# A change to a kernel

A Trainium2 kernel in raw Bass. Each change is traced through the code before it is run; then its result is given, and at the end why.

## The inputs

From the reference program:

~~~python
D_MODEL = 1024
BATCH = 1
SEQ = 512
DEPTH = 1
GRID_W = 64
CTX_LEN = 256
D_MIX = D_MODEL
RET_HEADS = 4
RET_WIDTH = D_MIX // 2
RET_DK = RET_WIDTH // RET_HEADS
RET_DV = RET_WIDTH // RET_HEADS
GLA_HEADS = 4
GLA_WIDTH = D_MIX - RET_WIDTH
GLA_DV = GLA_WIDTH // GLA_HEADS
GLA_DK = GLA_DV // 2
GLA_RANK = 16
GLA_GATE_NORM = 16.0
CHUNK = 64
ROPE_BASE = 10000.0
N_KEYS = 128
N_EXPERTS = N_KEYS * N_KEYS
PEER_HEADS = 8
PEER_TOPK = 16
PEER_DQ = 256
PEER_BLOCK = 128
N_MOD = 6
EPS = 1e-6
IN_SIZES = (RET_WIDTH, RET_WIDTH, RET_WIDTH, RET_WIDTH,
            GLA_HEADS * GLA_DK, GLA_HEADS * GLA_DK, GLA_WIDTH, GLA_WIDTH,
            GLA_RANK, GLA_RANK)
IN_COLS = sum(IN_SIZES)
F32 = jnp.float32
PLE_DIM = 256
D_MIX_2 = D_MODEL
CONV_WIDTH = D_MIX_2 // 2
CONV_HEADS = 8
POOL_WIDTH = D_MIX_2 - CONV_WIDTH
POOL_WINDOWS = (2, 4, 8, 16)
POOL_GROUP = POOL_WIDTH // len(POOL_WINDOWS)
IN_PROJ_WIDTH = 3 * CONV_WIDTH + POOL_WIDTH
CONV_K = 3
PEER_QDIM = 256
def setup_inputs(seed=0):
    out = dict(first_inputs(seed))
    for name, value in second_inputs(seed + 1).items():
        if name != "x":
            out[name + "_2"] = value
    return out
def setup_inputs(seed=0):
    import zlib
    import numpy as np
    out = dict(_drawn_inputs(seed))
    spreads = {}
    factors = {'norm1_w': 2.829,
     'gla_gk_bias_f': 3.721,
     'gla_gk_bias_b': 3.542,
     'g_ple_2': 7.811,
     'norm2_w': 2.708}
    for name, (base, spread) in spreads.items():
        noise = np.random.default_rng([zlib.crc32(name.encode()), seed]).standard_normal(out[name].shape)
        drawn = base * np.exp(spread * noise) if base else spread * noise
        out[name] = __import__('jax').numpy.asarray(drawn.astype(out[name].dtype))
    for name, factor in factors.items():
        out[name] = (out[name] * factor).astype(out[name].dtype)
    return out
~~~

## The kernel

This version passes the check below. Parts that the changes do not touch are left out, as marked.

~~~python
import numpy as np
from contextlib import ExitStack
import concourse.bass as bass
from concourse import mybir
P = 128
F32 = mybir.dt.float32
U32 = mybir.dt.uint32
ALU = mybir.AluOpType
ACT = mybir.ActivationFunctionType
AX_X = mybir.AxisListType.X
D = 1024
KT = D // P
L = 512
TT = L // P
# ... lines 15 to 25 left out
CW = 512
RING = 3
FWD, BWD = 0, 1
PH = 8
TOPK = 16
NKEYS = 128
PQ = PH * 2 * P
# ... lines 33 to 62 left out
CHUNK_LAST_JOB.update({("w_mod", CW * i): ("mod", i) for i in range(4)})
CHUNK_LAST_JOB.update({("w_mod", CW * i): ("modT", i) for i in range(6, 10)})
SUMMED_CHUNKS = (6, 7, 8, 9, 4, 5, 10, 11)
for _n in range(2):
    CHUNK_LAST_JOB.update({("w_mod", CW * (4 + _n)): ("g1", _n), ("w_mod", CW * (10 + _n)): ("g2", _n),
# ... lines 68 to 95 left out
STATS = ([("n1", t) for t in range(TT)] + [("nf", t) for t in range(TT - 1)] + [("gm", t) for t in range(TT - 1)]
         + [("nf", TT - 1), ("gm", TT - 1)] + [("gf", t) for t in range(TT)] + [("gp", t) for t in range(TT)]
         + [("fin", t) for t in range(TT)])
DIAGS = [s for s in STATS if s[0] not in ("nf", "fin")]
# ... lines 100 to 102 left out
        self.bank, self.before, self.turn, self.last_in = [], [], 0, {}
    def add(self, name, who, bank=None):
        if bank is None:
            bank, self.turn = self.turn, (self.turn + 1) % 8
        self.bank.append(bank)
        self.before.append(self.last_in.get(bank))
        self.last_in[bank] = len(self.names)
        self.names.append(name)
        self.who.append(who)
        self.total[who] += 1
        self.rank.append(self.total[who])
# ... lines 114 to 117 left out
def plan_jobs():
    jobs = PsumJobs()
    def tile(name, t, banks=(None, None), engines="AD"):
        for half, (who, bank) in enumerate(zip(engines, banks)):
            jobs.add(("nt", name, t, half), who, bank)
# ... lines 123 to 193 left out
            jobs.add(("kT", keys, g), "A")
        if keys == 0:
            jobs.add(("g2", 1), "D")
        jobs.add((name, 1, 0), "D")
        tile(norm, 0)
        jobs.add((name, 1, 1), "D", 6)
        for t in (2, 3):
            for n in range(2):
                jobs.add((name, t, n), "D", 2 + n)
            tile(norm, t - 1, (6, 7), "AD" if t == 2 else "AA")
        tile(norm, 3, (2, 3), "AA")
    project_and_normalise("wo", 0, "n1")
    for t in range(TT):
        tile("gm", t, (6, 7) if t < TT - 1 else (0, 1))
    for j in range(4):
        jobs.add(("cc", j), "A", 4 + 2 * j if j < 2 else None)
        jobs.add(("cv", j), "D", 5 + 2 * j if j < 2 else None)
    for g in range(4):
        jobs.add(("pu", g), "A")
    for j in range(4):
        jobs.add(("cb", j), "D")
    for g in range(4):
        jobs.add(("py", g), "A")
# ... lines 217 to 230 stand in the diff
    with ExitStack() as ctx:
        def sb(name, shape, dt=F32):
            return ctx.enter_context(nc.sbuf_tensor(name, shape, dt))
        def sem(name):
            return ctx.enter_context(nc.semaphore(name))
        X = sb("X", [P, TT, D])
        hT = sb("hT", [P, KT, L])
        ring = sb("ring", [P, RING * KT * CW])
        const = sb("const", [P, N_CONST])
        row_a = sb("row_a", [P, D])
        row_b = sb("row_b", [P, D])
        cols = sb("cols", [P, N_VEC])
        silu = sb("silu", [P, KT, 2])
        mod = sb("mod", [P, 6 * KT, 2])
        gain = sb("gain", [P, 3, KT])
        stat = sb("stat", [P, 4, TT + TC])
        tstat = sb("tstat", [P, 4, TT])
        hstat = sb("hstat", [P, 4, 2 * TT * HEADS])
        lg = sb("lg", [P, 4, 8])
        chunk_dec = sb("chunk_dec", [P, 4, TT])
        SCR = 25600
        scr = sb("scr", [P, SCR])
        banks = ctx.enter_context(nc.psum_tensor("banks", [P, 8 * 512], F32))
# ... lines 254 to 302 left out
        mod_rows = at(row_b, 0, 2, CW)[0:2]
# ... lines 304 to 306 left out
        w_q = at(scr, 8192, KT, PQ)
# ... lines 308 to 320 left out
        neg_max = at(scr, o + 80, 1)
        exp_s = at(scr, o + 96, TOPK)
        exp_sum = at(scr, o + 112, 1)
        exp_inv = at(scr, o + 113, 1)
        gate = at(scr, o + 128, 2, TOPK)
        picked = at(scr, o + 160, 2, TOPK)
        idx_f = at(scr, o + 192, TOPK)
        dots = at(scr, o + 208, 2, TOPK)
        gelu = at(scr, o + 240, 2, TOPK)
        weight = at(scr, o + 272, 2, TOPK)
        tile_diag = at(scr, o + 384, 3, P)
        key_i = sb("key_i", [P, 2, TOPK], U32)
        pos_i = sb("pos_i", [P, TOPK], U32)
        pos_ab = sb("pos_ab", [P, 2, TOPK], U32)
        idx = sb("idx", [P, IDX_SLOTS, TOPK], U32)
        mix = at(scr, 4096, KT, L)
        w_in_2 = w_q
        z_pad = [at(scr, 514 * i, 514) for i in range(2)]
        u_pad = [at(scr, 1028 + 528 * i, 528) for i in range(2)]
        win = [at(scr, 2084 + 528 * i, 528) for i in range(2)]
        c_gate = at(const, C_COS, 2, L)
        inv_cnt = at(const, C_AHEAD, 4, L)
        pool_w = at(scr, 24576, 4, P)
# ... lines 344 to 350 stand in the diff
        emptied = {"A": sem("act_emptied"), "D": sem("dve_emptied")}
        ident_in, const_in, vec_in, x_in, ctx_in, lg_in = sem("ident_in"), sem("const_in"), sem("vec_in"), sem("x_in"), sem("ctx_in"), sem("lg_in")
        lr_in, row_a_in, row_b_in = sem("lr_in"), sem("row_a_in"), sem("row_b_in")
        gap_zeroed = sem("gap_zeroed")
        chunk_in = [sem(f"chunk_in{i}") for i in range(RING)]
        w_q_in, w_mix_in, w_proj_in, inv_in, pool_w_in, p_in, out_done = (sem("w_q_in"), sem("w_mix_in"), sem("w_proj_in"), sem("inv_in"), sem("pool_w_in"), sem("p_in"),
                                                     sem("out_done"))
        silu_done, mod_step, mod_sum, gains_done, keys_in = sem("silu_done"), sem("mod_step"), sem("mod_sum"), sem("gains_done"), sem("keys_in")
        sumsq, meansq, root, rstd, rows_scaled = sem("sumsq"), sem("meansq"), sem("root"), sem("rstd"), sem("rows_scaled")
        t_sq, t_mean, t_root, t_rstd, t_diag = sem("t_sq"), sem("t_mean"), sem("t_root"), sem("t_rstd"), sem("t_diag")
        x_new = sem("x_new")
        rotating, roped = sem("rotating"), sem("roped")
        lg_act, lg_step = sem("lg_act"), sem("lg_step")
        exps, mask_step = sem("exps"), sem("mask_step")
        ones_set = sem("ones_set")
        la_abs, la_exp, la_ln, la_done = sem("la_abs"), sem("la_exp"), sem("la_ln"), sem("la_done")
        rg_silu = sem("rg_silu")
        g_sub, g_exp, g_mul, kc_mul = sem("g_sub"), sem("g_exp"), sem("g_mul"), sem("kc_mul")
        state_half, p_masked = sem("state_half"), sem("p_masked")
        head_step, head_root, y_step, y_done = sem("head_step"), sem("head_root"), sem("y_step"), sem("y_done")
        wo_mul = sem("wo_mul")
        pads_zeroed, conv_step, pool_step, pooled = sem("pads_zeroed"), sem("conv_step"), sem("pool_step"), sem("pooled")
        ple_mul, out_ready = sem("ple_mul"), sem("out_ready")
# ... lines 374 to 378 left out
        q_done, q_copied, s_done, s_copied = sem("q_done"), sem("q_copied"), sem("s_done"), sem("s_copied")
# ... lines 380 to 387 left out
        def full(eng, *name):
            n = jobs.number(*name)
            eng.wait_ge(bank_ready, n + 1)
            return psum[jobs.bank[n]]
        def empty(eng, *name):
            n = jobs.number(*name)
            eng.wait_ge(emptied[jobs.who[n]], jobs.rank[n])
        def all_empty(eng, *last):
            for w, n in jobs.upto(jobs.number(*last) + 1).items():
                eng.wait_ge(emptied[w], n)
# ... lines 398 to 404 left out
        def _(sp):
            wide = {"w_mod": a["w_mod"][0], "w_in": a["w_in"][0], "w_out": a["w_out"][0],
                    "w_o_2": a["w_o_2"][0]}
            def load_chunk(n):
                name, c0 = CHUNKS[n]
                if n >= RING:
                    chunk_read(sp, n - RING)
                s = chunk_in[n % RING]
                if name in wide:
                    sp.dma_start(chunk(n), wide[name].rearrange("(k p) n -> p k n", p=P)[:, :, c0:c0 + CW]).then_inc(s, 16)
                else:
                    raw = at(ring, (n % RING) * KT * CW, 2 * PH, P)
                    sp.dma_start(raw, a["sub_keys_2"][0].rearrange("h s n d -> n (h s) d")).then_inc(s, 16)
            for name, rows in VEC:
# ... lines 419 to 421 left out
                sp.dma_start(vrows[VEC_AT[name]:VEC_AT[name] + rows, :],
                             flat.rearrange("(r p) -> r p", p=P)).then_inc(vec_in, 16)
            sp.dma_start(ident, consts[:, C_IDENT:C_IDENT + P]).then_inc(ident_in, 16)
            for n in range(RING):
                load_chunk(n)
            sp.dma_start(X[:, :, :], a["x"][0].rearrange("(t p) d -> p t d", p=P)).then_inc(x_in, 16)
            sp.dma_start(xc, a["ctx"][0].rearrange("(t p) d -> p t d", p=P)).then_inc(ctx_in, 16)
            sp.dma_start(lg[:, 0, 0:4], a["ret_decay_f"][0].partition_broadcast(P)).then_inc(lg_in, 16)
            sp.dma_start(lg[:, 0, 4:8], a["ret_decay_b"][0].partition_broadcast(P)).then_inc(lg_in, 16)
            load_chunk(3)
            sp.dma_start(const[:, P:], consts[:, P:]).then_inc(const_in, 16)
            load_chunk(4)
            sp.wait_ge(gap_zeroed, 2)
            for d in (FWD, BWD):
                sp.dma_start(w_lr[:, :, 32 * d:32 * d + RANK],
                             a["w_in"][0].rearrange("(k p) n -> p k n", p=P)[:, :, W_LR + RANK * d:W_LR + RANK * (d + 1)]
                             ).then_inc(lr_in, 16)
                up, bias = (a["gla_gk_up_f"], a["gla_gk_bias_f"]) if d == FWD else (a["gla_gk_up_b"], a["gla_gk_bias_b"])
                sp.dma_start(gk_up[32 * d:32 * d + RANK, 256 * d:256 * (d + 1)], up[0]).then_inc(lr_in, 16)
                sp.dma_start(gk_up[32 * d + RANK:32 * d + RANK + 1, 256 * d:256 * (d + 1)], bias).then_inc(lr_in, 16)
            for n in (5, 6, 8, 7):
                load_chunk(n)
            for n in range(9, chunk_number("w_in", W_RG) + 1):
                load_chunk(n)
            sp.wait_ge(head_step, 2 * TT)
            sp.dma_start(row_a[:, :], a["b_mod"][0, 2 * D:3 * D].partition_broadcast(P)).then_inc(row_a_in, 16)
            sp.dma_start(row_b[:, :], a["b_mod"][0, 5 * D:6 * D].partition_broadcast(P)).then_inc(row_b_in, 16)
            for n in range(chunk_number("w_mod", CW * 5), chunk_number("w_out") + 1):
                load_chunk(n)
            load_chunk(chunk_number("w_out", CW))
            load_chunk(chunk_number("w_mod", CW * 11))
            full(sp, "yT", KT - 1)
            sp.dma_start(raw_keys[:, :, 0, :], a["peer_k1"][0].rearrange("h n d -> n h d")).then_inc(keys_in, 16)
            sp.dma_start(raw_keys[:, :, 1, :], a["peer_k2"][0].rearrange("h n d -> n h d")).then_inc(keys_in, 16)
# ... lines 456 to 467 stand in the diff
                load_chunk(n)
# ... lines 469 to 477 stand in the diff
                sp.dma_start(out[0, t * P:(t + 1) * P, :], X[:, t, :]).then_inc(out_done, 16)
            sp.wait_ge(out_done, 16 * TT)
        @block.gpsimd
        def _(pool):
            nc.gpsimd.memset(w_lr[:, :, :], 0.0).then_inc(gap_zeroed, 1)
            nc.gpsimd.memset(gk_up, 0.0).then_inc(gap_zeroed, 1)
            def sum_chunks(which):
                for c in which:
                    n, i = chunk_number("w_mod", CW * c), SUMMED_CHUNKS.index(c)
                    pool.wait_ge(chunk_in[n % RING], 16 * (n // RING + 1))
                    w = chunk(n)
                    nc.gpsimd.tensor_tensor(w, w, silu[:, :, 0:1].to_broadcast([P, KT, CW]), ALU.mult).then_inc(mod_step, 1)
                    for step, half in enumerate((4, 2, 1)):
                        pool.wait_ge(mod_step, 3 * i + step + 1)
                        nc.gpsimd.tensor_tensor(w[:, 0:half, :], w[:, 0:half, :], w[:, half:2 * half, :], ALU.add
                                                ).then_inc(mod_step if half > 1 else mod_sum, 1)
            pool.wait_ge(silu_done, 1)
            sum_chunks(SUMMED_CHUNKS[:6])
            for h in range(HEADS):
                for d in (FWD, BWD):
                    empty(pool, "gs", h, d)
                    v = g_p[2 * h + d]
                    sign = 1 if d == FWD else -1
# ... lines 501 to 503 left out
            def gathers(layer, table_u, table_v, last_projection):
# ... lines 505 to 527 left out
                full(pool, *last_projection)
# ... lines 529 to 538 left out
        def _(pe):
# ... lines 540 to 553 left out
            def tile_rows(name, t):
                i = DIAGS.index((name, t))
                pe.wait_ge(t_diag, i + 1)
                for half in range(2):
                    o = begin("nt", name, t, half)
                    for k in range(4):
                        c0 = (4 * half + k) * P
                        last = mm(o[:, k * P:(k + 1) * P], X[:, t, c0:c0 + P], tile_diag[:, i % 3, :], 0, 1)
                    last.then_inc(bank_ready, 1)
# ... lines 563 to 773 left out
            def peer(layer, raw_keys, name, w, norm, beside):
                def scores(n, h, first=False):
                    q, s = psum[4 + h % 2][:, 0:2 * P], psum[4 + h % 2][:, 2 * P:4 * P]
                    if not first:
                        pe.wait_ge(s_copied, n - 1)
                    for half in range(2):
                        for k in range(KT):
                            c0 = (2 * h + half) * P
                            last = mm(q[:, half * P:(half + 1) * P], w_q[:, k, c0:c0 + P], x_cur[:, k, :], k, KT)
                    last.then_inc(q_done, 1)
# ... lines 784 to 822 left out
                tile_rows(norm, 0)
                all_empty(pe, "nt", norm, 0, 1)
                pe.wait_ge(w_q_in, 16 * (2 * layer + 1))
                pe.wait_ge(x_cur_set, layer * TT + 1)
                scores(layer * TT * PH, 0, first=True)
                block_rows()
                scores(layer * TT * PH + 1, 1, first=True)
                project(name, 1, w, (1,))
                for t in (2, 3):
                    project(name, t, w)
                    tile_rows(norm, t - 1)
                tile_rows(norm, 3)
                all_empty(pe, "nt", norm, 3, 1)
                with pe.Fori(0, TT - 1) as b:
                    token_block(b + layer * TT, True)
                token_block(TT - 1 + layer * TT, False, beside)
            w = [use_chunk("w_out", CW * n) for n in range(2)]
            empty(pe, "yT", KT - 2)
            empty(pe, "yT", KT - 1)
            def mix_products(o, c0, tokens):
                for k in range(KT):
                    last = mm(o[:, tokens], w_in_2[:, k, c0:c0 + P], hT[:, k, tokens], k, KT)
                return last
            def mix_cols(name, j, c0):
# ... lines 847 to 853 stand in the diff
                empty(pe, "nt", "gm", TT - 2, 0)
                empty(pe, "nt", "gm", TT - 2, 1)
                for name, j, c0 in which:
                    mix_products(psum[jobs.bank[jobs.number(name, j)]], c0, early)
            beside = {2 + t: (lambda t=t: tile_rows("gm", t)) for t in range(TT - 1)}
            beside[PH - 3] = lambda: early_products(begun[:2])
            beside[PH - 1] = lambda: early_products(begun[2:])
            peer(0, raw_keys.rearrange("p h s d -> p (h s) d"), "wo", w, "n1", beside)
            tile_rows("gm", TT - 1)
            all_empty(pe, "nt", "gm", TT - 1, 1)
            for name, j, c0 in begun:
# ... lines 865 to 877 stand in the diff
                pe.wait_ge(pooled, g + 1)
                mm(o[:, :], pool_w[:, g, :], mix[:, 4 + g, :], 0, 1).then_inc(bank_ready, 1)
            empty(pe, "cb", 3)
            empty(pe, "py", 3)
            w = [use_chunk("w_o_2", CW * n) for n in range(2)]
            def p_cols():
                pe.wait_ge(p_in, 16)
                for k in range(2):
                    o = begin("pT", k)
# ... lines 887 to 921 stand in the diff
                o = full(act, *name)
                n = int(np.prod(dst.shape[1:]))
                src = o[0:dst.shape[0], 0:n]
                if len(dst.shape) == 3:
                    src = src.rearrange("p (a b) -> p a b", b=dst.shape[2])
                return nc.scalar.activation(dst, src, ACT.Copy, scale=scale)
            def squares(tiles):
                for t, (rows, junk) in enumerate(tiles):
                    act.wait_ge(x_in if t < TT else ctx_in, 16)
                    nc.scalar.activation(junk, rows, ACT.Square, accum_out=stat[:, 0, t:t + 1]).then_inc(sumsq, 1)
                act.wait_ge(meansq, 1)
                nc.scalar.activation(stat[:, 2, :], stat[:, 1, :], ACT.Sqrt).then_inc(root, 1)
            def tile_square(name, t):
                nc.scalar.activation(hT[:, :, t * P:(t + 1) * P], X[:, t, :].rearrange("p (k d) -> p k d", d=P), ACT.Square,
                                     accum_out=tstat[:, 0, t:t + 1]).then_inc(t_sq, 1)
            def tile_root(name, t):
                act.wait_ge(t_mean, STATS.index((name, t)) + 1)
                nc.scalar.activation(tstat[:, 2, t:t + 1], tstat[:, 1, t:t + 1], ACT.Sqrt).then_inc(t_root, 1)
            def tile_out(name, t, gains, shifts):
                for half in range(2):
                    if jobs.who[jobs.number("nt", name, t, half)] == "A":
                        o = full(act, "nt", name, t, half)
                        for j in range(4):
                            k = 4 * half + j
                            ins = nc.scalar.activation(hT[:, k, t * P:(t + 1) * P], o[:, j * P:(j + 1) * P], ACT.Identity,
                                                       bias=shifts(k), scale=gains(k))
                        ins.then_inc(emptied["A"], 1)
            def added(name, t):
                empty(act, name, t, 1)
# ... lines 951 to 978 left out
            for k in range(0, KT, 2):
                o = full(act, "norm", 0, k)
                nc.scalar.activation(hT[:, k, :], o[:, :], ACT.Identity, bias=mod[:, k, 0:1], scale=gain[:, 0, k:k + 1]
                                     ).then_inc(emptied["A"], 1)
            for k in range(0, KT, 2):
                o = full(act, "normc", k)
# ... lines 985 to 1001 left out
            for name, c0, n in (("lr", 0, L), ("lrc", L, LC)):
                o = full(act, name)
# ... lines 1004 to 1007 left out
            for t in range(TT + TC):
                o = full(act, "la", t)
# ... lines 1010 to 1023 left out
            for p in range(PAIRS):
                for d in (FWD, BWD):
                    i, last = 2 * p + d, P - 1 if d == FWD else 0
                    o = full(act, "cumc", p, d)
# ... lines 1028 to 1050 left out
            for t in range(TT):
                if t >= 2:
                    act.wait_ge(y_done, 1 + t - 1)
                o = full(act, "gg", t)
# ... lines 1055 to 1057 left out
            def peer(layer, gelu_func, name, norm, gains, shifts, beside):
                def rows_of(it, b):
                    nc.scalar.activation(x_cur, hT[:, :, bass.ds(b * P, P)], ACT.Copy).then_inc(x_cur_set, 1)
                def scores_out(n, h):
                    act.wait_ge(q_done, n + 1)
# ... lines 1063 to 1066 left out
                    nc.scalar.activation(score[:, h % 2, :, :].rearrange("p a b -> p (a b)"), psum[4 + h % 2][:, 2 * P:4 * P],
                                         ACT.Copy).then_inc(s_copied, 1)
# ... lines 1069 to 1086 left out
                def token_block(it, b, more, beside={}):
                    for h in range(1, PH):
                        if h == PH - 1 and more:
                            hold(act, q_done, it * PH + PH)
# ... lines 1091 to 1094 left out
                added(name, 0)
                tile_square(norm, 0)
                tile_root(norm, 0)
                for g in range(4):
                    copy_out(kT[:, 4 * g:4 * g + 4, :], "kT", layer, g).then_inc(emptied["A"], 1)
                tile_out(norm, 0, gains, shifts)
                empty(act, "nt", norm, 0, 0)
                empty(act, "nt", norm, 0, 1)
# ... lines 1103 to 1107 left out
                for t in (1, 2):
                    added(name, t)
                    tile_square(norm, t)
                    tile_root(norm, t)
                tile_out(norm, 1, gains, shifts)
                softmax_exp(n0 + 1)
                tile_out(norm, 2, gains, shifts)
                added(name, 3)
                tile_square(norm, 3)
                tile_root(norm, 3)
                tile_out(norm, 3, gains, shifts)
                all_empty(act, "nt", norm, 3, 1)
# ... lines 1120 to 1123 left out
            no_shift = lambda k: 0.0
            mix_gain = lambda k: col("g_mix_2", k)
            early = range(TT - 1)
            def first_squares():
                act.wait_ge(x_added, TT)
                act.wait_ge(x_cur_set, TT)
                for t in early:
                    tile_square("nf", t)
                for t in early:
                    tile_root("nf", t)
            def second_squares():
                act.wait_ge(x_new, TT - 1)
                for t in early:
                    tile_square("gm", t)
                for t in early:
                    tile_root("gm", t)
            beside = {1: first_squares, 2: second_squares}
            for t in early:
                beside[4 + t] = lambda t=t: tile_out("gm", t, mix_gain, no_shift)
            peer(0, ACT.Gelu, "wo", "n1", lambda k: gain[:, 2, k:k + 1], lambda k: mod[:, 3 * KT + k, 0:1], beside)
            act.wait_ge(x_added, 1 + TT)
            tile_square("nf", TT - 1)
            tile_root("nf", TT - 1)
            act.wait_ge(x_new, TT)
            tile_square("gm", TT - 1)
            tile_root("gm", TT - 1)
            tile_out("gm", TT - 1, mix_gain, no_shift)
            for j in range(4):
                if j >= 2:
                    empty(act, "cv", j - 2)
                copy_out(c_gate[:, j % 2, :], "cc", j).then_inc(emptied["A"], 1)
            act.wait_ge(pads_zeroed, 4)
            for g in range(4):
                if g >= 2:
                    act.wait_ge(pooled, g - 1)
                copy_out(u_pad[g % 2][:, PAD:PAD + L], "pu", g).then_inc(emptied["A"], 1)
            for g in range(4):
                copy_out(yT[:, 4 + g, :], "py", g, scale=col("pool_scale_2", g)).then_inc(emptied["A"], 1)
            def ple_squares():
                act.wait_ge(x_added, 2 * TT)
# ... lines 1164 to 1199 stand in the diff
            dve.sem_inc(u_used, SLOTS)
            dve.sem_inc(routed, 2)
            dve.sem_inc(x_added, 1)
            def scale_rows(tiles):
                dve.wait_ge(sumsq, len(tiles))
                V.tensor_scalar(stat[:, 1, :], stat[:, 0, :], 1.0 / D, EPS, ALU.mult, ALU.add).then_inc(meansq, 1)
                dve.wait_ge(root, 1)
                V.reciprocal(stat[:, 3, :], stat[:, 2, :]).then_inc(rstd, 1)
                dve.wait_ge(rstd, 1)
                for t, (src, dst) in enumerate(tiles):
                    V.tensor_scalar(dst, src, stat[:, 3, t:t + 1], None, ALU.mult).then_inc(rows_scaled, 1)
            def tile_mean(name, t):
                dve.wait_ge(t_sq, STATS.index((name, t)) + 1)
                V.tensor_scalar(tstat[:, 1, t:t + 1], tstat[:, 0, t:t + 1], 1.0 / D, EPS, ALU.mult, ALU.add).then_inc(t_mean, 1)
            def tile_rstd(name, t):
                s = STATS.index((name, t))
                dve.wait_ge(t_root, s + 1)
                V.reciprocal(tstat[:, 3, t:t + 1], tstat[:, 2, t:t + 1]).then_inc(t_rstd, 1)
                dve.wait_ge(t_rstd, s + 1)
                if (name, t) in DIAGS:
                    i = DIAGS.index((name, t))
                    if i >= 3:
                        full(dve, "nt", *DIAGS[i - 3], 1)
                    V.tensor_scalar(tile_diag[:, i % 3, :], ident, tstat[:, 3, t:t + 1], None, ALU.mult).then_inc(t_diag, 1)
            def tile_stats(name, t):
                tile_mean(name, t)
                tile_rstd(name, t)
            def tile_out(name, t, gains, shifts):
                o = full(dve, "nt", name, t, 1)
                for k in range(4):
                    dst, src = hT[:, 4 + k, t * P:(t + 1) * P], o[:, k * P:(k + 1) * P]
                    if shifts is None:
                        ins = V.tensor_scalar(dst, src, gains(4 + k), None, ALU.mult)
                    else:
                        ins = V.tensor_scalar(dst, src, gains(4 + k), shifts(4 + k), ALU.mult, ALU.add)
                ins.then_inc(emptied["D"], 1)
            def tile_final(name, t, weights, done):
                tile_rstd(name, t)
                V.scalar_tensor_tensor(X[:, t, :], X[:, t, :], tstat[:, 3, t:t + 1], weights, ALU.mult, ALU.mult
                                       ).then_inc(done, 1)
            def modulation(c):
                o = full(dve, "mod", c)
                if c >= 2:
                    full(dve, "modT", c - 2)
                V.tensor_copy(mod_rows[:, c % 2, :], o[0:2, :]).then_inc(emptied["D"], 1)
            def modulation_cols(c):
                o = full(dve, "modT", c)
# ... lines 1247 to 1249 left out
            def summed_cols(c):
                o = full(dve, "modT", c)
# ... lines 1252 to 1255 left out
            o = full(dve, "cols")
            V.tensor_copy(cols[:, :], o[:, 0:N_VEC]).then_inc(emptied["D"], 1)
# ... lines 1258 to 1279 left out
            for k in range(1, KT, 2):
                o = full(dve, "norm", 0, k)
                V.tensor_scalar(hT[:, k, :], o[:, :], gain[:, 0, k:k + 1], mod[:, k, 0:1], ALU.mult, ALU.add
                                ).then_inc(emptied["D"], 1)
            for k in range(1, KT, 2):
                o = full(dve, "normc", k)
                V.tensor_scalar(hTc[:, k, :], o[:, 0:LC], gain[:, 1, k:k + 1], mod[:, k, 1:2], ALU.mult, ALU.add
                                ).then_inc(emptied["D"], 1)
            def rope(name, first):
                for h in range(HEADS):
                    x = (rkT if name == "rk" else rqT)[:, h, :]
                    tmp = rot_tmp[:, h % 2, :]
                    o = full(dve, name + "rot", h)
                    V.tensor_tensor(tmp, o[:, :], sin_t, ALU.mult).then_inc(emptied["D"], 1)
# ... lines 1294 to 1311 left out
            for h in range(HEADS):
                if h >= 1:
                    full(dve, "ro", h - 1)
                dve.wait_ge(mask_step, 3 * h + 3)
                for j in range(TT + TC):
                    o = full(dve, "rs", h, j)
# ... lines 1318 to 1321 left out
                    V.tensor_tensor(r_p[:, j, :], o[:, :], m, ALU.mult).then_inc(emptied["D"], 1)
# ... lines 1323 to 1327 left out
            def gate_row(name, n, row, bias_in):
                dve.wait_ge(bias_in, 16)
                o, r = full(dve, name, n), row[:, n * CW:(n + 1) * CW]
                V.tensor_tensor(r, o[:, :], r, ALU.add).then_inc(emptied["D"], 1)
# ... lines 1332 to 1350 left out
            for t in range(TT + TC):
                o = full(dve, "la", t)
                dve.wait_ge(la_abs, t + 1)
                V.tensor_scalar(la[:, t, :], o[:, :], 0.0, 1.0 / GATE_NORM, ALU.min, ALU.mult).then_inc(emptied["D"], 1)
# ... lines 1355 to 1363 left out
            for t in range(1, TT, 2):
                o = full(dve, "gv", t)
                V.tensor_copy(gv[:, t, :], o[:, :]).then_inc(emptied["D"], 1)
            head_roots(0)
            o = full(dve, "gvc", 1)
            V.tensor_copy(gvc[:, 1, :], o[:, :]).then_inc(emptied["D"], 1)
# ... lines 1370 to 1372 left out
            for p in range(PAIRS):
                for d in (FWD, BWD):
                    i = 2 * p + d
                    mid, last = (P // 2 - 1, P - 1) if d == FWD else (P // 2, 0)
                    o = full(dve, "cum", p, d)
                    if i >= 1:
                        full(dve, "kdT", (i - 1) // 2, (i - 1) % 2)
                    V.tensor_copy(G, o[:, :]).then_inc(emptied["D"], 1)
# ... lines 1381 to 1393 left out
                    o = full(dve, "s0", p, d)
                    V.tensor_copy(state[0:64, i, c, :], o[0:64, 0:DV]).then_inc(state_half, 1)
                    V.tensor_copy(state[64:128, i, c, :], o[64:128, DV:2 * DV]).then_inc(emptied["D"], 1)
                    for s in range(TT - 1):
                        to = c + 1 if d == FWD else c - 1
                        o = full(dve, "up", p, d, s)
# ... lines 1400 to 1418 left out
            gate_row("g2", 0, row_b, row_b_in)
# ... lines 1420 to 1426 left out
            for k in range(1, KT, 2):
                o = full(dve, "yT", k)
                V.tensor_copy(yT[:, k, :], o[:, :]).then_inc(emptied["D"], 1)
            empty(dve, "g1", 1)
            dve.wait_ge(gains_done, 3)
            def peer(layer, name, norm, gains, shifts, beside):
                def add_projection(t, halves=(0, 1)):
                    for n in halves:
                        o, x = full(dve, name, t, n), X[:, t, n * CW:(n + 1) * CW]
# ... lines 1436 to 1438 left out
                        V.tensor_tensor(x, o[:, :], x, ALU.add).then_inc(emptied["D"], 1)
                def route(n, h):
# ... lines 1441 to 1446 left out
                    hold(dve, s_copied, n + 1)
# ... lines 1448 to 1493 left out
                def softmax(n, h):
# ... lines 1495 to 1497 left out
                    V.tensor_scalar(gate[:, h % 2, :], exp_s, exp_inv, None, ALU.mult).then_inc(route_step, 1)
# ... lines 1499 to 1504 left out
                def weights(n, h):
                    dve.wait_ge(gelu_done, n + 1)
                    V.tensor_tensor(weight[:, h % 2, :], gelu[:, h % 2, :], gate[:, h % 2, :], ALU.mult).then_inc(weighted, 1)
                def add_output(it, b):
                    dve.wait_ge(v_used, it * (PH * TOPK) + (PH * TOPK + V_CREDIT))
                    if layer == 0:
                        V.tensor_tensor(peer_sum, peer_sum, row_b[:, :], ALU.mult).then_inc(sum_scaled, 1)
# ... lines 1512 to 1534 left out
                if layer == 0:
                    gate_row("g2", 1, row_b, row_b_in)
                add_projection(1, (0,))
                tile_out(norm, 0, gains, shifts)
# ... lines 1539 to 1546 left out
                tile_out(norm, 1, gains, shifts)
# ... lines 1548 to 1557 left out
            early = range(TT - 1)
            mix_gain = lambda k: col("g_mix_2", k)
            def early_final():
                for t in early:
                    tile_mean("nf", t)
                dve.wait_ge(row_a_in, 32)
                for t in early:
                    tile_final("nf", t, row_a[:, :], x_new)
            def early_diagonals():
                for t in early:
                    tile_mean("gm", t)
                for t in early:
                    tile_rstd("gm", t)
            beside = {1: early_final, 2: early_diagonals}
            for t in early:
                beside[4 + t] = lambda t=t: tile_out("gm", t, mix_gain, None)
            peer(0, "wo", "n1", lambda k: gain[:, 2, k:k + 1], lambda k: mod[:, 3 * KT + k, 0:1], beside)
            tile_mean("nf", TT - 1)
            tile_final("nf", TT - 1, row_a[:, :], x_new)
            tile_stats("gm", TT - 1)
            tile_out("gm", TT - 1, mix_gain, None)
            dve.wait_ge(pads_zeroed, 4)
            for j in range(4):
                z, y = z_pad[j % 2], mix[:, j, :]
                empty(dve, "cc", j)
                o = full(dve, "cv", j)
                V.tensor_tensor(z[:, 1:1 + L], o[:, :], c_gate[:, j % 2, :], ALU.mult).then_inc(emptied["D"], 1)
                empty(dve, "cv", j)
                V.tensor_scalar(y, z[:, 0:L], col("conv_w_2", j), None, ALU.mult).then_inc(conv_step, 1)
                for tap in (1, 2):
                    dve.wait_ge(conv_step, 3 * j + tap)
                    V.scalar_tensor_tensor(y, z[:, tap:tap + L], col("conv_w_2", 4 * tap + j), y, ALU.mult, ALU.add
                                           ).then_inc(conv_step, 1)
            dve.wait_ge(inv_in, 16)
            steps = 0
            for g, w in enumerate(WINDOWS):
                empty(dve, "pu", g)
                src, n, span, dst = u_pad[g % 2], L + 2 * PAD, 1, 0
                while span < w:
                    n -= span
                    V.tensor_tensor(win[dst][:, 0:n], src[:, 0:n], src[:, span:span + n], ALU.add).then_inc(pool_step, 1)
                    steps += 1
                    dve.wait_ge(pool_step, steps)
                    src, dst, span = win[dst], 1 - dst, 2 * span
                y = mix[:, 4 + g, :]
                V.tensor_tensor(y, src[:, PAD - w // 2:PAD - w // 2 + L], inv_cnt[:, g, :], ALU.mult).then_inc(pool_step, 1)
                steps += 1
                dve.wait_ge(pool_step, steps)
                V.tensor_tensor(y, y, u_pad[g % 2][:, PAD:PAD + L], ALU.subtract).then_inc(pooled, 1)
            full(dve, "cb", 3)
            dve.wait_ge(conv_step, 12)
            for j in range(4):
# ... lines 1610 to 1637 stand in the diff
           "g_ffn_2", "w_q_2", "sub_keys_2", "expert_u_2", "expert_v_2", "g_ple_2", "w_ple_gate_2", "w_ple_proj_2",
           "g_final_2"]
def kernel(**inputs):
    import concourse.bacc as bacc
    from concourse.bass_utils import run_bass_kernel_spmd
    nc = bacc.Bacc("TRN2", target_bir_lowering=False, num_devices=1)
    arrays = {f"in_{n}": np.ascontiguousarray(inputs[n]) for n in _INPUTS}
    arrays["shape_tables"], arrays["inverse_counts"] = shape_constants()
    aps = {n: nc.dram_tensor(n, v.shape, F32, kind="ExternalInput").ap() for n, v in arrays.items()}
    out = nc.dram_tensor("out", (1, L, D), F32, kind="ExternalOutput").ap()
    build(nc, {n: aps[f"in_{n}"] for n in _INPUTS}, aps["shape_tables"], aps["inverse_counts"], out)
    r = run_bass_kernel_spmd(nc, [arrays], core_ids=[0])
    return r.results[0]["out"]
~~~

## The check

Each version is built for the chip and then run in the instruction-level simulator with its race detector on. The run must end, and the outputs must be finite and agree with the reference within bounds. A version can fail by a data race, a semaphore race, a deadlock, NaN or inf, wrong values, a read of memory that it has not written, or a refusal by the build. The simulator fills memory that was never written with NaN and refuses most reads of bytes that still belong to an earlier tile.

## Change 1, to the kernel above

~~~diff
--- before.py
+++ after.py
@@ -217,14 +217,23 @@
     project_and_normalise("wo2", 1, "gf")
     for t in range(TT - 1):
         tile("gp", t, (6, 7))
+    def gates(t):
+        for n in range(2):
+            jobs.add(("gate", t, n), "A", 6 + n)
+    def products(t):
+        for n in range(2):
+            jobs.add(("pp", t, n), "D", 4 + n)
+    gates(0)
     for k in range(2):
-        jobs.add(("pT", k), "A", 6 + k)
-    for t in range(TT):
-        if t == TT - 1:
-            tile("gp", t, (0, 1))
-        for n in range(2):
-            jobs.add(("gate", t, n), "A", 4 + 2 * n)
-            jobs.add(("pp", t, n), "D", 5 + 2 * n)
+        jobs.add(("pT", k), "A", 4 + k)
+    products(0)
+    gates(1)
+    products(1)
+    gates(2)
+    products(2)
+    tile("gp", TT - 1, (0, 1))
+    gates(3)
+    products(3)
     return jobs
 def build(nc, a, consts, inv_counts, out):
     jobs = plan_jobs()
@@ -344,7 +353,7 @@
         w_ple, w_proj = w_q[:, :, 0:D], w_q[:, 0:2, D:2 * D]
         p_rows = w_q[:, 2, D:2 * D].rearrange("p (t d) -> p t d", d=256)
         pT = w_q[:, 3, D:2 * D].rearrange("p (k t) -> p k t", t=L)
-        ple_gate = w_q[:, 4, D:2 * D].rearrange("p (n c) -> p n c", c=CW)
+        ple_gate = w_q[:, 4:8, D:2 * D].rearrange("p t (n c) -> p t n c", c=CW)
         def col(name, k, n=1):
             return cols[:, VEC_AT[name] + k:VEC_AT[name] + k + n]
         bank_ready = sem("bank_ready")
@@ -456,12 +465,13 @@
             sp.dma_start(w_q, a["peer_w_q"][0].rearrange("(k p) n -> p k n", p=P)).then_inc(w_q_in, 16)
             all_empty(sp, "wo", TT - 1, 1)
             sp.dma_start(row_a[:, :], a["norm_f_w"].partition_broadcast(P)).then_inc(row_a_in, 16)
-            sp.wait_ge(q_done, TT * PH)
+            sp.wait_ge(q_done, TT * PH - PH // 2)
             w_in_2_rows = a["w_in_2"][0].rearrange("(k p) n -> p k n", p=P)
-            sp.dma_start(w_in_2[:, :, CW:3 * CW], w_in_2_rows[:, :, CW:3 * CW]).then_inc(w_q_in, 16)
+            sp.dma_start(w_in_2[:, :, 0:2 * CW], w_in_2_rows[:, :, CW:3 * CW]).then_inc(w_q_in, 16)
             sp.wait_ge(x_added, 1 + TT)
-            for g in (3, 0):
-                sp.dma_start(w_in_2[:, :, g * CW:(g + 1) * CW], w_in_2_rows[:, :, g * CW:(g + 1) * CW]).then_inc(w_mix_in, 16)
+            for g, source in ((2, 3), (3, 0)):
+                sp.dma_start(w_in_2[:, :, g * CW:(g + 1) * CW], w_in_2_rows[:, :, source * CW:(source + 1) * CW]
+                             ).then_inc(w_mix_in, 16)
             sp.dma_start(inv_cnt, inv_counts.partition_broadcast(P)).then_inc(inv_in, 16)
             sp.dma_start(pool_w, a["pool_w_2"][0].rearrange("g c d -> c g d")).then_inc(pool_w_in, 16)
             for n in range(chunk_number("w_o_2"), len(CHUNKS)):
@@ -469,9 +479,10 @@
             sp.dma_start(row_b[:, :], a["g_final_2"].partition_broadcast(P)).then_inc(row_b_in, 16)
             full(sp, "cb", 3)
             sp.dma_start(w_q, a["w_q_2"][0].rearrange("(k p) n -> p k n", p=P)).then_inc(w_q_in, 16)
+            sp.wait_ge(q_done, 2 * TT * PH - PH // 2)
+            sp.dma_start(w_ple, a["w_ple_gate_2"][0].rearrange("(k p) n -> p k n", p=P)).then_inc(w_q_in, 16)
             sp.wait_ge(q_done, 2 * TT * PH)
             sp.dma_start(p_rows, a["p_2"][0, 0].rearrange("(t p) d -> p t d", p=P)).then_inc(p_in, 16)
-            sp.dma_start(w_ple, a["w_ple_gate_2"][0].rearrange("(k p) n -> p k n", p=P)).then_inc(w_q_in, 16)
             sp.dma_start(w_proj, a["w_ple_proj_2"][0].rearrange("(k p) n -> p k n", p=P)).then_inc(w_proj_in, 16)
             for t in range(TT):
                 sp.wait_ge(out_ready, t + 1)
@@ -847,7 +858,7 @@
                 o = begin(name, j)
                 mix_products(o, c0 + j * P, slice(0, L)).then_inc(bank_ready, 1)
             early, late = slice(0, L - P), slice(L - P, L)
-            begun = [("cc", 0, CW), ("cv", 0, 2 * CW), ("cc", 1, CW + P), ("cv", 1, 2 * CW + P)]
+            begun = [("cc", 0, 0), ("cv", 0, CW), ("cc", 1, P), ("cv", 1, CW + P)]
             def early_products(which):
                 pe.wait_ge(w_q_in, 32)
                 pe.wait_ge(s_copied, TT * PH)
@@ -865,13 +876,13 @@
                 mix_products(begin(name, j), c0, late).then_inc(bank_ready, 1)
             pe.wait_ge(x_added, 1 + TT)
             for j in range(2, 4):
-                mix_cols("cc", j, CW)
-                mix_cols("cv", j, 2 * CW)
+                mix_cols("cc", j, 0)
+                mix_cols("cv", j, CW)
             pe.wait_ge(w_mix_in, 32)
             for g in range(4):
-                mix_cols("pu", g, 3 * CW)
+                mix_cols("pu", g, 2 * CW)
             for j in range(4):
-                mix_cols("cb", j, 0)
+                mix_cols("cb", j, 3 * CW)
             pe.wait_ge(pool_w_in, 16)
             for g in range(4):
                 o = begin("py", g)
@@ -887,35 +898,45 @@
                     for t in range(TT):
                         last = nc.tensor.transpose(o[:, t * P:(t + 1) * P], p_rows[:, t, k * P:(k + 1) * P], ident)
                     last.then_inc(bank_ready, 1)
-            def gated(t):
+            def gates(t):
                 for n in range(2):
                     o = begin("gate", t, n)
                     for k in range(KT):
                         last = mm(o[:, :], hT[:, k, t * P:(t + 1) * P], w_ple[:, k, n * CW:(n + 1) * CW], k, KT)
                     last.then_inc(bank_ready, 1)
+            def products(t):
+                for n in range(2):
                     o = begin("pp", t, n)
                     for k in range(2):
                         last = mm(o[:, :], pT[:, k, t * P:(t + 1) * P], w_proj[:, k, n * CW:(n + 1) * CW], k, 2)
                     last.then_inc(bank_ready, 1)
-            def first_gated():
-                p_cols()
+            def first_gates():
                 pe.wait_ge(w_q_in, 64)
-                pe.wait_ge(w_proj_in, 16)
-                pe.wait_ge(s_copied, 2 * TT * PH)
                 empty(pe, "nt", "gp", 0, 0)
                 empty(pe, "nt", "gp", 0, 1)
+                gates(0)
+            def transpose_p():
+                pe.wait_ge(s_copied, 2 * TT * PH)
+                p_cols()
+            def second_gates():
+                pe.wait_ge(w_proj_in, 16)
                 empty(pe, "pT", 1)
-                gated(0)
-            beside = {2 + t: (lambda t=t: tile_rows("gp", t)) for t in range(TT - 1)}
-            beside[PH - 3] = first_gated
+                products(0)
+                empty(pe, "nt", "gp", 1, 0)
+                empty(pe, "nt", "gp", 1, 1)
+                gates(1)
+            beside = {1 + t: (lambda t=t: tile_rows("gp", t)) for t in range(TT - 1)}
+            beside.update({4: first_gates, 5: transpose_p, 6: second_gates})
             peer(1, at(ring, (chunk_number("keys_2") % RING) * KT * CW, 2 * PH, P), "wo2", w, "gf", beside)
+            products(1)
             empty(pe, "nt", "gp", TT - 2, 0)
             empty(pe, "nt", "gp", TT - 2, 1)
-            for t in range(1, TT):
-                if t == TT - 1:
-                    tile_rows("gp", t)
-                    all_empty(pe, "nt", "gp", t, 1)
-                gated(t)
+            gates(2)
+            products(2)
+            tile_rows("gp", TT - 1)
+            all_empty(pe, "nt", "gp", TT - 1, 1)
+            gates(3)
+            products(3)
         @block.scalar
         def _(act):
             def copy_out(dst, *name, scale=1.0):
@@ -1164,36 +1185,36 @@
                 act.wait_ge(x_cur_set, 2 * TT)
                 for t in early:
                     tile_square("gp", t)
+                for t in early:
+                    tile_root("gp", t)
             ple_gain = lambda k: col("g_ple_2", k)
-            beside = {1: ple_squares, 2: lambda: [tile_root("gp", t) for t in early]}
-            for t in early:
-                beside[4 + t] = lambda t=t: tile_out("gp", t, ple_gain, no_shift)
-            def p_out():
-                tile_out("gp", TT - 2, ple_gain, no_shift)
+            def gates(t):
+                for n in range(2):
+                    o = full(act, "gate", t, n)
+                    nc.scalar.activation(ple_gate[:, t, n, :], o[:, :], ACT.Sigmoid).then_inc(emptied["A"], 1)
+            def first_gates():
+                gates(0)
                 for k in range(2):
                     copy_out(pT[:, k, :], "pT", k).then_inc(emptied["A"], 1)
-            def gates(t):
-                for n in range(2):
-                    if t >= 1:
-                        empty(act, "pp", t - 1, n)
-                    o = full(act, "gate", t, n)
-                    nc.scalar.activation(ple_gate[:, n, :], o[:, :], ACT.Sigmoid).then_inc(emptied["A"], 1)
-            beside[6] = p_out
-            beside[7] = lambda: gates(0)
+            beside = {1: ple_squares, 6: first_gates}
+            for t in early:
+                beside[3 + t] = lambda t=t: tile_out("gp", t, ple_gain, no_shift)
             peer(1, ACT.Gelu_apprx_tanh, "wo2", "gf", lambda k: col("g_ffn_2", k), no_shift, beside)
+            gates(1)
             act.wait_ge(x_added, 1 + 2 * TT)
             tile_square("gp", TT - 1)
             tile_root("gp", TT - 1)
-            for t in range(1, TT):
+            for t in range(2, TT):
                 if t == TT - 1:
                     tile_out("gp", t, ple_gain, no_shift)
                 gates(t)
-                added("pp", t - 1)
-                tile_square("fin", t - 1)
-                tile_root("fin", t - 1)
-            added("pp", TT - 1)
-            tile_square("fin", TT - 1)
-            tile_root("fin", TT - 1)
+                added("pp", t - 2)
+                tile_square("fin", t - 2)
+                tile_root("fin", t - 2)
+            for t in range(TT - 2, TT):
+                added("pp", t)
+                tile_square("fin", t)
+                tile_root("fin", t)
         @block.vector
         def _(dve):
             V = nc.vector
@@ -1610,28 +1631,36 @@
                 o = full(dve, "cb", j)
                 V.tensor_tensor(yT[:, j, :], o[:, :], mix[:, j, :], ALU.mult).then_inc(emptied["D"], 1)
             ple_gain = lambda k: col("g_ple_2", k)
-            beside = {1: lambda: [tile_mean("gp", t) for t in early], 2: lambda: [tile_rstd("gp", t) for t in early]}
-            for t in early:
-                beside[4 + t] = lambda t=t: tile_out("gp", t, ple_gain, None)
+            def ple_diagonals():
+                for t in early:
+                    tile_mean("gp", t)
+                for t in early:
+                    tile_rstd("gp", t)
             def add_gated(t):
                 for n in range(2):
                     empty(dve, "gate", t, n)
                     o, x = full(dve, "pp", t, n), X[:, t, n * CW:(n + 1) * CW]
-                    V.tensor_tensor(o[:, :], o[:, :], ple_gate[:, n, :], ALU.mult).then_inc(ple_mul, 1)
+                    V.tensor_tensor(o[:, :], o[:, :], ple_gate[:, t, n, :], ALU.mult).then_inc(ple_mul, 1)
                     dve.wait_ge(ple_mul, 2 * t + n + 1)
                     V.tensor_tensor(x, o[:, :], x, ALU.add).then_inc(emptied["D"], 1)
-            beside[7] = lambda: add_gated(0)
+            def final(t):
+                tile_mean("fin", t)
+                tile_final("fin", t, row_b[:, :], out_ready)
+            beside = {1: ple_diagonals}
+            for t in early:
+                beside[3 + t] = lambda t=t: tile_out("gp", t, ple_gain, None)
             peer(1, "wo2", "gf", lambda k: col("g_ffn_2", k), None, beside)
             tile_stats("gp", TT - 1)
+            add_gated(0)
+            add_gated(1)
             dve.wait_ge(row_b_in, 32)
-            for t in range(1, TT):
-                if t == TT - 1:
-                    tile_out("gp", t, ple_gain, None)
-                add_gated(t)
-                tile_mean("fin", t - 1)
-                tile_final("fin", t - 1, row_b[:, :], out_ready)
-            tile_mean("fin", TT - 1)
-            tile_final("fin", TT - 1, row_b[:, :], out_ready)
+            final(0)
+            add_gated(2)
+            tile_out("gp", TT - 1, ple_gain, None)
+            final(1)
+            add_gated(3)
+            final(2)
+            final(3)
 _INPUTS = ["x", "c", "ctx", "c_ctx", "w_mod", "b_mod", "norm1_w", "norm2_w", "w_in", "ret_decay_f", "ret_decay_b",
            "gla_gk_up_f", "gla_gk_bias_f", "gla_gk_up_b", "gla_gk_bias_b", "w_out", "peer_w_q", "peer_k1", "peer_k2",
            "peer_down", "peer_up", "norm_f_w", "p_2", "g_mix_2", "w_in_2", "conv_w_2", "pool_w_2", "pool_scale_2", "w_o_2",
~~~

### Trace

1. Hunks in order.
 - Job plan: gate jobs move to banks 6/7; pT and pp to 4/5; order gate 0, pT, pp 0, gate 1, pp 1, gate 2, pp 2, gp 3, gate 3, pp 3.
 - `ple_gate` grows from row 4 to rows 4:8 of `w_q`, columns 1024:2048.
 - SP: `q_done` thresholds 28 and 60; `w_in_2` groups permuted; `w_ple` loaded before `p_rows`.
 - PE: column offsets of cc, cv, pu, cb; gates split from products; beside keys 1 to 6.
 - ScalarE and VectorE: beside keys shift, tail reordered, the `empty(act, "pp", t - 1, n)` wait removed.

2. Early weight load, layer 0. `scores` reads `c0 = (2 * h + half) * P`, so head 0 reads columns 0:256, head 3 reads 768:1024, head 4 starts at 1024 and head 7 ends at 2048. Threshold `TT * PH - PH // 2` is 28: blocks 0 to 2 give 24, heads 0 to 3 of the last block give four more. The DMA writes columns 0:1024, whose last reader is the matmul that raises the 28th count. That increment sits on `last`, an engine instruction, which the Trainium skill's PSUM page says fires on completion, and matmuls complete in order. Heads 4 to 7 use disjoint columns. Columns 1024:2048 are written only after `x_added` 1+TT, which includes the initial increment of 1 and all four blocks, so every score is over.

3. Do the permuted groups meet their readers? Source 512:1536 goes to 0:1024: cc reads from 0, cv from `CW`, and `begun` holds (0, CW, P, CW + P). Source group 3 goes to 2, read by pu at `2 * CW`; source 0 goes to 3, read by cb at `3 * CW`. For j=3, cc ends at 512 and cv at 1024. The pairs `(2, 3), (3, 0)` agree, and `w_mix_in` 32 still counts both loads.

4. Layer 1: threshold 60 is 56 plus heads 0 to 3. `w_ple` is `w_q[:, :, 0:D]`, again heads 0 to 3. Values of `w_q_in`: 16, 32, 48 (`w_q_2`), 64 (`w_ple`). The peer waits for 48 before it can raise `q_done` to 60, so the fourth load cannot help meet 48. `first_gates` waits for 64. `p_rows` (row 2), `w_proj` (rows 0:2), upper columns, wait for `q_done` 64. pT is row 3 and gates are rows 4 to 7: no overlap. Shape: [P, 4, 1024] splits to [P, 4, 2, 512], and each `ple_gate[:, t, n, :]` is [P, 512].

5. Does PE issue jobs in plan order? Keys 1, 2, 3: gp 0, 1, 2. Key 4: gate 0. Key 5: pT 0, 1. Key 6: pp 0, gate 1. Tail: pp 1, gate 2, pp 2, gp 3, gate 3, pp 3. That matches, so `bank_ready` numbering holds. ScalarE empties gp 0, 1, 2 (keys 3 to 5), gate 0, pT, gate 1, gate 2, gp 3, gate 3: rank order. VectorE empties gp 0, 1, 2, then pp 0, 1, 2, gp 3, pp 3: rank order.

6. Beside cycles. The body of `begin` is left out; it is taken to wait for the bank's earlier job to be emptied. PE key 2 (gp 1, bank 6) then needs gp 0 emptied, at ScalarE and VectorE key 3. PE key 3 needs key 4; PE key 4 (gate 0) needs gp 2 emptied at key 5. Old code: PE key 3 needed key 4, key 4 needed key 5, and pT at key 5 needed key 6. So PE lagging by one key is the same distance as before.
 PE key 1 now waits for `t_diag`, made at VectorE key 1 from ScalarE key 1. There the exchange is squares, means, roots, reciprocals, and neither side waits for a new PE job. gp 0 to gp 2 wait for gf 1 to gf 3 through `DIAGS[i - 3]`, all finished. Layer 0 has the same PE-with-same-key wait at key 2. The interior of `token_block` is left out.

7. ScalarE key 6 is tighter. It does `gates(0)` and then copies pT, while PE's `transpose_p` at key 5 first waits `s_copied` 2*TT*PH = 64. Formerly p_cols preceded that wait, and only ScalarE key 7 depended on it. So: does ScalarE copy head 7's scores before its key 6 callback? If not, ScalarE waits for pT, PE waits for `s_copied`, and the two block each other. The printed lines bear on this partly: the prologue already runs `softmax_exp(n0 + 1)`, so the loop's trip h naturally serves head h+1, putting head 7 at trip 6 or earlier. The old PE wait for 64 at key 5 means scores 7 is issued by then. The place of the callback inside ScalarE's trip is in left-out lines, so no failure is shown, but it stays the main doubt.

8. A second question hangs on the same place. Gate 0 is written to row 4, columns 1024:2048, while head 7 reads row 4, columns 1792:2048. Full "gate" 0 comes from PE key 4, which need not follow scores 7. `scores_out` does `act.wait_ge(q_done, n + 1)`; if head 7 is taken before the callback, ScalarE has seen 64 and the write is ordered. Under the ordering that avoids step 7's block, this closes too.

9. Banks. pT enters 4/5 after `s_copied` 64, so ScalarE has stopped reading there. `products(0)` follows `empty(pe, "pT", 1)`. Gate 1 enters 6/7 after gate 0 is emptied, at ScalarE key 6. Gate and product readers sit in different banks, so there is no collision. In `add_gated` only one input is PSUM, legal for VectorE, and the output is fp32.

10. Gate storage. Four slots `ple_gate[:, t, n, :]` are each written once, so dropping the wait for the previous product leaves no overwrite. The reader has `empty(dve, "gate", t, n)`. `ple_mul` counts 2t+n+1 run 1 to 8 in t order.

11. Tail cycles. VectorE: gp 3 stats wait for ScalarE after gate 1, ready from PE key 6. Then pp 0 and pp 1; PE `products(1)` needs pp 0 emptied. `final(0)` needs ScalarE's fin 0, after gate 2, which PE issues once gate 1 is emptied. `add_gated(2)` precedes VectorE's gp 3 half, and PE's `all_empty` needs both; satisfied. ScalarE's gate 3 then follows, fin 1 after it, and `final(1)` has what it needs. `products(3)` needs pp 2 emptied, already done. Then fin 2, fin 3. STATS order gp 3, fin 0 to 3 matches the square and mean order.

12. Overwrites of hT. `tile_square("fin", t)` writes tile t of hT after `added("pp", t)`; pp t is issued by PE behind gates t, and matmuls complete in order, so gates' reads are over. `gates(1)` and `gates(2)` wait for both halves of gp 1 and gp 2; `all_empty` covers gp 3.

13. Weighing: columns, banks, counters and tail order agree. No fault is proven. The riskiest new access is the sigmoid's write to row 4 of `w_q`, closed by `act.wait_ge(q_done, n + 1)` if head 7 precedes the key 6 callback, a place not printed. The likely failure otherwise would be a deadlock at key 6. The forecast is a pass.

Verdict before the run: it passes the check (chance of passing: 77 in 100).

### Result

The version passed the check.

## Why change 1 passed

A near version deadlocked:

~~~text
DeadlockException: Deadlock detected!
simulate(): machine quiescent with 24 timeline(s) still parked — deadlock:
  core 0 I-11683: parked on SemWait { wait: SyncWait { sync_type: semaphore, id: 102, ant_name: Some("dve_emptied"), wait_mode: sem_ge_imm, wait_value: Some(132), wait_reg: None }, receive_overhead_ns: 12 }
  core 0 I-14282: parked on SemWait { wait: SyncWait { sync_type: semaphore, id: 100, ant_name: Some("bank_ready"), wait_mode: sem_ge_imm, wait_value: Some(259), wait_reg: None }, receive_overhead_ns: 8 }
[cut]
~~~

From that version to this one:

~~~diff
--- before.py
+++ after.py
@@ -1657,6 +1657,6 @@
             final(0)
             add_gated(2)
+            tile_out("gp", TT - 1, ple_gain, None)
             final(1)
-            tile_out("gp", TT - 1, ple_gain, None)
             add_gated(3)
             final(2)
~~~

The tightest place is the VectorE tail. `final(1)` begins with `tile_mean("fin", 1)`, which waits on `t_sq` for ScalarE's square of fin 1. ScalarE makes that square in its t=3 trip, after `tile_out("gp", t, ple_gain, no_shift)` and `gates(3)`. PE issues gate 3 only after `all_empty(pe, "nt", "gp", TT - 1, 1)`, which includes the VectorE half of gp 3. VectorE's `tile_out("gp", TT - 1, ple_gain, None)` must therefore come before `final(1)`, and here it does.

The near version put it after. VectorE then waited for fin 1, ScalarE for gate 3, and PE for VectorE's own unreached `tile_out`: a cycle on every schedule. The message shows a wait on `dve_emptied` for 132 and one on `bank_ready` for 259. These are likely PE's `all_empty` and ScalarE's `full(act, "gate", t, n)`. The message names neither the engines nor the jobs, and the full job list is not printed, so the values cannot be recounted.

The deciding rule comes from the code: an engine's in-order wait must not precede that same engine's increment on which the wait depends through other engines. `final(0)` is safe earlier because fin 0 follows gate 2, which does not need gp 3.

The trace in hindsight. The forecast was right. Step 11 decided it: it follows the VectorE half of gp 3, then gate 3, then fin 1, and finds that `final(1)` "has what it needs". Step 13 ranked another access as riskiest.

Step 7 is false in "only ScalarE key 7 depended on it": VectorE's old key 7, `add_gated(0)`, also needed products issued after that PE wait.

Step 6 rested on the left-out body of `begin`. Steps 7 and 8 rested on the left-out place of ScalarE's callback. The passing run settles both doubts for this build in the simulator: no block at key 6 and no reported race on row 4. It settles nothing about the chip.

To carry over. When a tail is reordered across engines, take each wait on another engine's result and follow what that result needs; if the chain returns to an instruction later on the waiting engine, the order deadlocks. Here that meant emptying gp 3 before waiting for fin 1.
